# A change to a kernel

A Trainium2 kernel in Tile. Each change is traced through the code before it is run; then its result is given, and at the end why.

## The inputs

From the reference program:

~~~python
D_MODEL = 1024
BATCH = 1
SEQ = 256
DEPTH = 2
HEAD_DIM = 64
N_HEADS_A = 8
N_KV_A = 2
HPG_A = N_HEADS_A // N_KV_A
N_HEADS_B = 8
N_HEADS = N_HEADS_A + N_HEADS_B
WIDTH_A = N_HEADS_A * HEAD_DIM
WIDTH_B = N_HEADS_B * HEAD_DIM
MIX_WIDTH = WIDTH_A + WIDTH_B
KV_A = N_KV_A * HEAD_DIM
IN_SPLITS = (WIDTH_A, KV_A, KV_A, KV_A, KV_A, KV_A, KV_A, N_HEADS_A * 3, WIDTH_B, WIDTH_B, WIDTH_B)
IN_WIDTH = sum(IN_SPLITS)
CMP_LEN = 32
CMP_STRIDE = 16
CMP_HIDDEN = 256
SEL_BLOCK = 64
SEL_TOPK = 16
WIN_A = 512
NSA_QBLOCK = 64
DIL_PAIRS = ((128, 1), (512, 4), (2048, 16))
N_BUCKETS = 32
MAX_DISTANCE = 2048
D_FF = 2816
N_EXPERTS = 8
TOP_K = 2
D_FF_EXPERT = 3584
MOE_CHUNK = 256
RMS_EPS = 1e-6
NEG = -1e30
SCALE = HEAD_DIM ** -0.5
kernel_name = 'hymba_nsa_dilated_moe_trunk'
_drawn_inputs = setup_inputs
def setup_inputs(seed: int = 0) -> dict:
    key = jax.random.key(seed)
    k = jax.random.split(key, 24)
    n_dense = (DEPTH + 1) // 2
    n_moe = DEPTH // 2
    def nrm(kk, shape, scale):
        return jax.random.normal(kk, shape, jnp.float32) * scale
    def gain(kk, shape):
        return 1.0 + 0.02 * jax.random.normal(kk, shape, jnp.float32)
    return {
        'x': nrm(k[0], (BATCH, SEQ, D_MODEL), 1.0),
        'rel_bias': nrm(k[1], (N_BUCKETS, N_HEADS), 0.5),
        'attn_norm': gain(k[2], (DEPTH, D_MODEL)),
        'w_in': nrm(k[3], (DEPTH, D_MODEL, IN_WIDTH), D_MODEL ** -0.5),
        'nsa_q_norm': gain(k[4], (DEPTH, HEAD_DIM)),
        'nsa_k_norm': gain(k[5], (DEPTH, 3, HEAD_DIM)),
        'cmp_pos': nrm(k[6], (DEPTH, 2, CMP_LEN, HEAD_DIM), 0.1),
        'cmp_w1': nrm(k[7], (DEPTH, 2, CMP_LEN * HEAD_DIM, CMP_HIDDEN), (CMP_LEN * HEAD_DIM) ** -0.5),
        'cmp_b1': nrm(k[8], (DEPTH, 2, CMP_HIDDEN), 0.01),
        'cmp_w2': nrm(k[9], (DEPTH, 2, CMP_HIDDEN, HEAD_DIM), CMP_HIDDEN ** -0.5),
        'dil_q_norm': gain(k[10], (DEPTH, HEAD_DIM)),
        'dil_k_norm': gain(k[11], (DEPTH, HEAD_DIM)),
        'out_norm': gain(k[12], (DEPTH, MIX_WIDTH)),
        'w_out': nrm(k[13], (DEPTH, MIX_WIDTH, D_MODEL), MIX_WIDTH ** -0.5),
        'ffn_norm': gain(k[14], (DEPTH, D_MODEL)),
        'ffn_w_gate': nrm(k[15], (n_dense, D_MODEL, D_FF), D_MODEL ** -0.5),
        'ffn_w_up': nrm(k[16], (n_dense, D_MODEL, D_FF), D_MODEL ** -0.5),
        'ffn_w_down': nrm(k[17], (n_dense, D_FF, D_MODEL), D_FF ** -0.5),
        'router_w': nrm(k[18], (n_moe, D_MODEL, N_EXPERTS), D_MODEL ** -0.5),
        'exp_w_gate': nrm(k[19], (n_moe, N_EXPERTS, D_MODEL, D_FF_EXPERT), D_MODEL ** -0.5),
        'exp_w_up': nrm(k[20], (n_moe, N_EXPERTS, D_MODEL, D_FF_EXPERT), D_MODEL ** -0.5),
        'exp_w_down': nrm(k[21], (n_moe, N_EXPERTS, D_FF_EXPERT, D_MODEL), D_FF_EXPERT ** -0.5),
    }
def setup_inputs(seed=0):
    import zlib
    import numpy as np
    out = dict(_drawn_inputs(seed))
    spreads = {}
    factors = {'nsa_k_norm': 3.559, 'cmp_b1': 3.361, 'dil_q_norm': 2.712, 'dil_k_norm': 3.335}
    for name, (base, spread) in spreads.items():
        noise = np.random.default_rng([zlib.crc32(name.encode()), seed]).standard_normal(out[name].shape)
        drawn = base * np.exp(spread * noise) if base else spread * noise
        out[name] = jnp.asarray(drawn.astype(out[name].dtype))
    for name, factor in factors.items():
        out[name] = (out[name] * factor).astype(out[name].dtype)
    return out
~~~

## The kernel

This version passes the check below. Parts that the changes do not touch are left out, as marked.

~~~python
import math
from contextlib import ExitStack
import numpy as np
import concourse.bass as bass
import concourse.tile as tile
from concourse import mybir
from concourse._compat import with_exitstack
F32 = mybir.dt.float32
F32R = mybir.dt.float32r
BF16 = mybir.dt.bfloat16
I32 = mybir.dt.int32
U32 = mybir.dt.uint32
# ... lines 13 to 17 left out
S = 256
NT = 2
D = 1024
KD = 8
L = 2
HD = 64
DFF = 2816
KFF = DFF // 128
NE = 8
FE = 3584
EPS = 1e-6
BIG = 1e30
NCMP = 15
W_A = 1304
GELU_C = math.sqrt(2.0 / math.pi)
C_ID, C_TRI, C_IOTA, C_BDM, C_VALID, C_END = 0, 128, 256, 386, 394, 396
R_AN, R_FN, R_ON, R_POS, R_B1, R_END = 0, 16, 32, 48, 112, 120
W1_AFTER = 0
MM, TR, ACC = 3, 2, 2
COMPRESS_FIRST = False
# ... lines 38 to 44 stand in the diff
        self.nc, self.specs, self.plain = nc, specs, plain
        self.raw_pool, self.part_pool = raw_pool, part_pool
        self.n_raw, self.n_part = n_raw, n_part
        self.raw = {}
        self.spare = {}
        self.ready = []
        self.loaded = self.used = 0
    def load(self, upto):
        while self.loaded < min(upto, len(self.specs)):
            src, nk, w = self.specs[self.loaded]
            if self.loaded in self.spare:
                t = self.raw_pool.tile([128, 2048], F32, name="raw", tag=self.spare[self.loaded])
            else:
                t = self.raw_pool.tile([128, 2048], F32, name="raw", tag="raw", bufs=self.n_raw)
            self.nc.sync.dma_start(out=t[:, :nk * w].rearrange("p (k w) -> p k w", w=w), in_=src)
            self.raw[self.loaded] = t
            self.loaded += 1
    def take_raw(self, i):
        self.load(i + 1)
        _, nk, w = self.specs[i]
        return self.raw.pop(i)[:, :nk * w].rearrange("p (k w) -> p k w", w=w)
    def next_raw(self):
# ... lines 67 to 69 left out
        _, nk, w = self.specs[self.used]
        self.used += 1
        return raw, nk, w
# ... lines 73 to 75 left out
    def take(self):
        raw, nk, w = self.next_raw()
        out = []
        step = max(1, 1024 // w // 2 * 2)
        for k in range(0, nk, step):
            m = min(step, nk - k)
            src = raw[:, k:k + m, :].rearrange("p k w -> p (k w)")
            hi = self.part_pool.tile([128, 1024], F32R, name="whi", tag="whi", bufs=self.n_part)
            lo = self.part_pool.tile([128, 1024], F32R, name="wlo", tag="wlo", bufs=self.n_part)
            self.parts(src, hi[:, :m * w], lo[:, :m * w])
            out += [(hi[:, i * w:(i + 1) * w], lo[:, i * w:(i + 1) * w]) for i in range(m)]
        return out
class Flow:
# ... lines 89 to 93 left out
    def hi(self):
        ws = self.ws
        if ws.used < len(ws.specs):
            raw, nk, w = ws.next_raw()
            src = raw.rearrange("p k w -> p (k w)")
            hi = self.pool.tile([128, 2048], F32R, name="whi", tag="ehi", bufs=N_HI)
            ws.nc.scalar.activation(hi, src, AF.Copy)
            self.his.append((src, hi, nk, w))
    def lo(self):
        if self.his:
            src, hi, nk, w = self.his.pop(0)
            lo = self.pool.tile([128, 2048], F32R, name="wlo", tag="elo", bufs=N_LO)
            self.ws.nc.vector.tensor_tensor(out=lo, in0=src, in1=hi.bitcast(F32), op=ALU.subtract)
            self.full.append([(hi[:, i * w:(i + 1) * w], lo[:, i * w:(i + 1) * w]) for i in range(nk)])
            self.freed += 1
            self.ws.load(self.freed + self.deep)
    def take(self):
        return self.full.pop(0)
@with_exitstack
def trunk_kernel(ctx: ExitStack, tc: tile.TileContext, T: dict, out: bass.AP):
# ... lines 114 to 116 left out
    main = ctx.enter_context(tc.tile_pool(name="main", bufs=1))
    ps = ctx.enter_context(tc.tile_pool(name="ps", bufs=2, space=PSUM))
    dram = ctx.enter_context(tc.tile_pool(name="dram", bufs=1, space=DRAM))
    def bank(tag, bufs, name):
        return ps.tile([128, 512], F32, name=name, tag=tag, bufs=bufs)
    def mm_bank(name):
        return bank("mm", MM, name)
    def tr_bank(name):
        return bank("tr", TR, name)
    def cmp_bank(name):
        return bank("cmp", 1, name)
    def acc_bank(name):
        return bank("acc", ACC, name)
    BANKS_A = (tr_bank,)
    BANKS_B = (tr_bank, cmp_bank)
    specs, plain, w1_at = [], set(), []
    def cols(w, k0, nk, c0, cw):
        specs.append((w[k0 * 128:(k0 + nk) * 128, c0:c0 + cw].rearrange("(k p) f -> p k f", p=128), nk, cw))
    def rows(w, r0, nk):
        specs.append((w[r0 * 128:(r0 + nk) * 128, :].rearrange("(k p) f -> p k f", p=128), nk, D))
# ... lines 137 to 143 stand in the diff
            cols(w, 0, 4, c0, cw)
            cols(w, 4, 4, c0, cw)
        for i, (c0, cw) in enumerate(B_CHUNKS):
            cols(w, 0, 4, W_A + c0, cw)
            cols(w, 4, 4, W_A + c0, cw)
            if i == W1_AFTER:
                w1_at.append(len(specs))
                for q in range(2):
                    for v in range(2):
                        cols(T["cmp_w1"][l, v], q * 8, 8, 0, 256)
                        plain.add(len(specs) - 1)
        w = T["w_out"][l]
        for k0 in (0, 4):
            for c0 in (0, 512):
                cols(w, k0, 4, c0, 512)
        if l % 2 == 0:
            for c0, cw in FFN_CHUNKS:
                for w in (T["ffn_w_gate"][l // 2], T["ffn_w_up"][l // 2]):
                    cols(w, 0, 4, c0, cw)
                    cols(w, 4, 4, c0, cw)
            for c0 in (0, 512):
                for k0 in range(0, KFF, 4):
                    cols(T["ffn_w_down"][l // 2], k0, min(4, KFF - k0), c0, 512)
        else:
            seq = [(e, c) for e in range(NE) for c in range(len(MOE_CHUNKS))]
            first = len(specs)
# ... lines 170 to 185 stand in the diff
    sp.dma_start(out=vec0, in_=T["attn_norm"].rearrange("l (k p) -> (l k) p", p=128))
    cc = const.tile([128, C_END], F32, name="cc")
    sp.dma_start(out=cc, in_=T["c_pack"])
    for c in range(2):
        for t in range(NT):
            f = slice(c * 512, (c + 1) * 512)
            sp.dma_start(out=h[t][:, f], in_=T["x"][0, t * 128:(t + 1) * 128, f])
        ws.load(c + 1)
    ws.load(4)
    ident = cc[:, C_ID:C_ID + 128]
    tri = cc[:, C_TRI:C_TRI + 128]
    iota = cc[:, C_IOTA:C_IOTA + NE]
    slot = cc[:, C_IOTA + 1:C_IOTA + 129]
    bdm = cc[:, C_BDM:C_BDM + 8]
    valid = cc[:, C_VALID:C_VALID + 1]
    def columns(vec, name):
        n = vec.shape[0]
        b = tr_bank(name)
        pe.transpose(b[:, :n], vec, ident[:n, :n])
# ... lines 205 to 211 left out
    def gain(row, l, k):
        return column(row + l * KD + k)
    def late_constants():
        vec1 = const.tile([R_END - R_FN, 128], F32, name="vec1")
        for row, end, v in ((R_FN, R_ON, T["ffn_norm"].rearrange("l (k p) -> (l k) p", p=128)),
                            (R_ON, R_POS, T["out_norm"].rearrange("l (k p) -> (l k) p", p=128)),
                            (R_POS, R_B1, T["cmp_pos"].rearrange("l v (q r) d -> (l v q) (r d)", r=2)),
                            (R_B1, R_END, T["cmp_b1"].rearrange("l v (u p) -> (l v u) p", p=128))):
# ... lines 220 to 222 left out
        for r in range(2):
            pool.dma_start(out=vec2[0:2, r], in_=T["nsa_q_norm"])
            pool.dma_start(out=vec2[2:8, r], in_=T["nsa_k_norm"].rearrange("l b d -> (l b) d"))
            pool.dma_start(out=vec2[8:10, r], in_=T["dil_q_norm"])
            pool.dma_start(out=vec2[10:12, r], in_=T["dil_k_norm"])
        relb = const.tile([32, 16], F32, name="relb")
        pool.dma_start(out=relb, in_=T["rel_bias"])
        w2 = const.tile([128, L * 2, 2, HD], F32, name="w2")
        pool.dma_start(out=w2, in_=T["cmp_w2"].rearrange("l v (u p) d -> p (l v) u d", p=128))
        wr = const.tile([128, KD, NE], F32, name="wr")
        pool.dma_start(out=wr, in_=T["router_w"][0].rearrange("(k p) e -> p k e", p=128))
        tv2 = tr_bank("tv2")
        pe.transpose(tv2[:, :12], vec2.rearrange("p r d -> p (r d)"), ident[:12, :12])
# ... lines 236 to 238 left out
        dve.tensor_scalar(out=qg, in0=hg, scalar1=-(HD ** -0.5), scalar2=None, op0=ALU.mult)
# ... lines 240 to 242 left out
    before = const.tile([128, 128], BF16, name="before")
    dve.tensor_copy(before, tri)
    scr = dram.tile([16, 512], F32, name="scr")
    def bias_rows(apool):
        oh = apool.tile([32, 512], F32, name="oh", tag="ns", bufs=2)
        pool.dma_start(out=oh, in_=T["c_onehot"])
        cn = apool.tile([16, 512], F32, name="cn", tag="ns", bufs=2)
        pool.dma_start(out=cn, in_=T["c_neg"])
# ... lines 251 to 253 left out
        dve.scalar_tensor_tensor(out=rv, in0=b[0:16, :], scalar=-1.0, in1=cn, op0=ALU.mult, op1=ALU.add)
        sp.dma_start(out=scr, in_=rv)
    def rsqrt(ms, shape, name):
        y = main.tile(shape, F32, name=f"y_{name}", tag="rs_y_" + name, bufs=2)
        w = main.tile(shape, F32, name=f"w_{name}", tag="rs_w_" + name)
        ish = main.tile(shape, I32, name=f"i_{name}", tag="rs_i_" + name)
        dve.tensor_single_scalar(out=ish, in_=ms.bitcast(I32), scalar=1, op=ALU.logical_shift_right)
        dve.tensor_scalar(out=y.bitcast(I32), in0=ish, scalar1=-1.0, scalar2=float(0x5f3759df),
                          op0=ALU.mult, op1=ALU.add)
        for _ in range(3):
            dve.tensor_tensor(out=w, in0=y, in1=y, op=ALU.mult)
            dve.scalar_tensor_tensor(out=w, in0=w, scalar=-0.5, in1=ms, op0=ALU.mult, op1=ALU.mult)
            dve.scalar_tensor_tensor(out=y, in0=w, scalar=1.5, in1=y, op0=ALU.add, op1=ALU.mult)
        return y
    def mean_eps(ss, shape, n, name):
        ms = main.tile(shape, F32, name=f"ms_{name}", tag="rs_m_" + name, bufs=2)
        dve.tensor_scalar(out=ms, in0=ss, scalar1=1.0 / n, scalar2=EPS, op0=ALU.mult, op1=ALU.add)
        return ms
    def row_rstd(src, n, name):
        ss = main.tile([128, NT], F32, name="ss", tag="ss_" + name, bufs=2)
        for t in range(NT):
            junk = main.tile([128, D], BF16, name="junk", tag="junk")
            act.activation(junk[:, :n], src[t], AF.Square, accum_out=ss[:, t:t + 1])
        return rsqrt(mean_eps(ss, [128, NT], n, name), [128, NT], name)
    def split_psum(hi, lo, src, scale=None):
        if scale is None:
            act.activation(hi, src, AF.Copy)
            dve.tensor_tensor(out=lo, in0=src, in1=hi.bitcast(F32), op=ALU.subtract)
        else:
            act.activation(hi, src, AF.Copy, scale=scale)
            dve.scalar_tensor_tensor(out=lo, in0=src, scalar=scale, in1=hi.bitcast(F32),
                                     op0=ALU.mult, op1=ALU.subtract)
    def transpose_split(src, row, l, hi, lo, ks):
        for i in range(0, len(ks), 2):
            b = tr_bank("ut").rearrange("p (k t) -> p k t", k=2)
            for j in range(2):
                c = (i + j) * 128
                for t in range(NT):
                    pe.transpose(b[:, j, t * 128:(t + 1) * 128], src[t][:, c:c + 128], ident)
            for j in range(2):
                split_psum(hi[:, i + j, :], lo[:, i + j, :], b[:, j, :], gain(row, l, ks[i + j]))
    def lift(row, l, c0, cw, hi, lo):
        ks = range(c0 // 128, (c0 + cw) // 128)
        k = slice(ks[0], ks[-1] + 1)
        transpose_split([h[t][:, c0:c0 + cw] for t in range(NT)], row, l, hi[:, k, :], lo[:, k, :], ks)
    def turn_h(c0, cw, ht):
        for k in range(c0 // 128, (c0 + cw) // 128, 2):
            b = tr_bank("ut")
            for j in range(2):
                for t in range(NT):
                    pe.transpose(b[:, j * S + t * 128:j * S + (t + 1) * 128], h[t][:, (k + j) * 128:(k + j + 1) * 128],
                                 ident)
            dst = ht[:, k:k + 2, :].rearrange("p k t -> p (k t)")
# ... lines 307 to 310 left out
    def residual(c0, cw, y, scale=None):
        for t in range(NT):
            f = h[t][:, c0:c0 + cw]
            if scale is None:
                dve.tensor_tensor(out=f, in0=y[t], in1=f, op=ALU.add)
            else:
                dve.scalar_tensor_tensor(out=f, in0=y[t], scalar=scale[:, t:t + 1], in1=f, op0=ALU.mult, op1=ALU.add)
    def parts():
        hi = main.tile([128, KD, S], F32R, name="uhi", tag="uhi")
        lo = main.tile([128, KD, S], F32R, name="ulo", tag="ulo")
# ... lines 321 to 323 left out
    def out_banks(bank, cw):
        if cw == 512:
            return [bank("y") for _ in range(NT)]
        b = bank("y")
        return [b[:, t * cw:(t + 1) * cw] for t in range(NT)]
    def product3(dst, xh, xl, wh, wl, first, last):
        pe.matmul(dst, xh, wh, start=first, stop=False)
        pe.matmul(dst, xl, wh, start=False, stop=False)
        pe.matmul(dst, xh, wl, start=False, stop=last)
    def dense(dst, hi, lo, cw):
        for half in range(2):
            for k, (wh, wl) in enumerate(ws.take(), half * 4):
                for t in range(NT):
                    c = slice(t * 128, (t + 1) * 128)
                    product3(dst[t][:, :cw], hi[:, k, c], lo[:, k, c], wh, wl, k == 0, k == KD - 1)
    def attention(l, apool, hi, lo, following):
        ta = [main.tile([128, 4, 384], F32, name=f"ta{g}", tag=f"x{g}") for g in range(2)]
        tb = main.tile([128, 8, 256], F32, name="tb", tag="x3")
# ... lines 342 to 351 left out
        def back_to_front(tbl, hd, x0, n, step=1):
            last = tbl.shape[-1] - 1 - x0
            return tbl[:, hd, last:(last - n * step if last >= n * step else None):-step]
        rs = row_rstd(h, D, "h")
        qv = main.tile([128, 2, NT, 512], F32, name="qv", tag="x7")
        qa, vb = qv[:, 0], qv[:, 1]
        pa = main.tile([128, NT, W_A - 512], F32, name="pa", tag="x6")
        pb = main.tile([128, NT, 1024], F32, name="pb", tag="x5")
        def project(c0, cw, off=0):
            dst = [mm_bank("pj") for _ in range(NT)]
            dense(dst, hi, lo, cw)
            return dst
        def evacuate(dst, pj, c0, cw):
            for t in range(NT):
                act.activation(pj[:, t, c0:c0 + cw], dst[t][:, :cw], AF.Copy, scale=rs[:, t:t + 1])
        def head_rstd(src, n, name, scale=None):
            ss = apool.tile([128, NT, n], F32, name="hss", tag="hss_" + name)
            for t in range(NT):
                sq = apool.tile([128, 512], F32, name="sq", tag="sq", bufs=SQ)
                for i, v in enumerate(src[t]):
                    w = v.shape[-1]
                    act.activation(sq[:, i * w:(i + 1) * w], v, AF.Square,
                                   scale=1.0 if scale is None else scale[:, t:t + 1])
                dve.tensor_reduce(out=ss[:, t, :], in_=sq[:, :n * HD].rearrange("p (n d) -> p n d", d=HD),
                                  axis=AX.X, op=ALU.add)
            r = rsqrt(mean_eps(ss, [128, NT, n], HD, name), [128, NT, n], name)
            if scale is not None:
                dve.tensor_tensor(out=r, in0=r, in1=scale.unsqueeze(2).to_broadcast([128, NT, n]), op=ALU.mult)
            return r
        def norm_heads(dst, pj, c0, name, paired=False):
            r = head_rstd([[dst[t]] for t in range(NT)], 8, name, rs)
            for t in range(NT):
                o = pj[:, t, c0:c0 + 512]
                if paired:
                    dve.tensor_tensor(out=o.rearrange("p (i g d) -> p g i d", g=2, d=HD),
                                      in0=dst[t].rearrange("p (g i d) -> p g i d", g=2, d=HD),
                                      in1=r[:, t, :].rearrange("p (g i) -> p g i", g=2).unsqueeze(3)
                                      .to_broadcast([128, 2, 4, HD]), op=ALU.mult)
                else:
                    dve.tensor_tensor(out=o.rearrange("p (i d) -> p i d", d=HD),
                                      in0=dst[t].rearrange("p (i d) -> p i d", d=HD),
                                      in1=r[:, t, :].unsqueeze(2).to_broadcast([128, 8, HD]), op=ALU.mult)
        def norm_keys():
            k = [[pa[:, t, 256:384], pa[:, t, 512:640]] for t in range(NT)]
            r = head_rstd(k, 4, "ka")
            for t in range(NT):
                for i in range(2):
                    v = k[t][i].rearrange("p (n d) -> p n d", d=HD)
                    dve.tensor_tensor(out=v, in0=v, in1=r[:, t, 2 * i:2 * i + 2].unsqueeze(2)
                                      .to_broadcast([128, 2, HD]), op=ALU.mult)
        def heads_t(dst, pj, c0, n, scale):
            for i in range(0, n, 2):
                m = min(2, n - i)
                b = tr_bank("ht")
                for j in range(m):
                    for t in range(NT):
                        c = c0 + (i + j) * 128
                        pe.transpose(b[:, j * S + t * 128:j * S + (t + 1) * 128], pj[:, t, c:c + 128], ident)
                if isinstance(dst, tuple):
                    hi, lo = [d[:, i:i + m, :].rearrange("p i t -> p (i t)") for d in dst]
                    split_psum(hi, lo, b[:, :m * S], scale)
                else:
                    act.activation(dst[:, i:i + m, :].rearrange("p i t -> p (i t)"), b[:, :m * S], AF.Copy, scale=scale)
        def branch(units, t, scores, vpj, tbl, banks):
# ... lines 416 to 418 left out
            def front(u, k):
# ... lines 420 to 423 left out
                for i, (hd, _, _, den) in enumerate(u):
                    c = slice(i * J, (i + 1) * J)
                    dve.tensor_tensor_reduce(ns[:, c], b[:, c], back_to_front(tbl[hd // 4], hd % 4, x0, J), 1.0, 3.0e38,
                                             ALU.add, ALU.min, mn[:, i:i + 1])
# ... lines 428 to 445 left out
            for k, u in enumerate(units):
                _, ns = front(u, k)
# ... lines 448 to 600 left out
        def group_b(ob):
            qkt = main.tile([128, 8, S], F32, name="qktb", tag="x4")
# ... lines 603 to 605 left out
            for t in range(NT):
# ... lines 607 to 610 left out
                def scores(b, u):
                    for i, (hd, _, _, _) in enumerate(u):
# ... lines 613 to 621 left out
                dve.tensor_tensor(out=ob[:, t, :].rearrange("p (i d) -> p i d", d=HD),
                                  in0=o.rearrange("p (i d) -> p i d", d=HD),
                                  in1=rd.unsqueeze(2).to_broadcast([128, 8, HD]), op=ALU.mult)
        def w_out(oh, ol, scale, banks, after=None):
            for c in range(2):
                w = ws.take()
                for g0, cw in column_groups(c, after is not None):
                    y = out_banks(banks[c], cw)
                    g = slice(g0, g0 + cw)
                    for t in range(NT):
                        s = slice(t * 128, (t + 1) * 128)
                        for k, (wh, wl) in enumerate(w):
                            product3(y[t], oh[:, k, s], ol[:, k, s], wh[:, g], wl[:, g], k == 0, k == 3)
                    residual(c * 512 + g0, cw, y, scale)
# ... lines 636 to 644 left out
        po = main.tile([128, 8, S], F32R, name="po", tag="uhi")
# ... lines 646 to 649 left out
        pob = main.tile([128, 8, S], F32R, name="pob", tag="x4")
        transpose_split([ob[:, t, :] for t in range(NT)], R_ON, l, pob[:, 0:4], pob[:, 4:8], range(4, 8))
        w_out(po[:, 0:4], po[:, 4:8], ra, (mm_bank, mm_bank))
        rb = row_rstd([ob[:, t, :] for t in range(NT)], 512, "ob")
        nxt, after = following()
        w_out(pob[:, 0:4], pob[:, 4:8], rb, (mm_bank, acc_bank), after)
        return nxt
    def ffn(l, hi, lo):
        rs = row_rstd(h, D, "h")
        th, tl = [[main.tile([128, 8, S], F32R, name=name, tag=f"x{x0 + i}") for i in range(3)]
                  for name, x0 in (("th", 1), ("tl", 4))]
        def turn(c0, cw, hc):
            for f in range(0, cw // 128, 2):
                b = tr_bank("fT")
                for j in range(2):
                    for t in range(NT):
                        pe.transpose(b[:, j * S + t * 128:j * S + (t + 1) * 128],
                                     hc[:, t, (f + j) * 128:(f + j + 1) * 128], ident)
                i, k = divmod(c0 // 128 + f, 8)
                split_psum(th[i][:, k:k + 2, :].rearrange("p k t -> p (k t)"),
                           tl[i][:, k:k + 2, :].rearrange("p k t -> p (k t)"), b)
        for i, (c0, cw) in enumerate(FFN_CHUNKS):
            gh = main.tile([128, 2, NT, 512], F32, name="gh", tag=("x0", "x7")[i % 2])
            sg, hc = gh[:, 0], gh[:, 1]
            gb = [mm_bank("fg") for _ in range(NT)]
            dense(gb, hi, lo, cw)
            for t in range(NT):
                act.activation(sg[:, t, :cw], gb[t][:, :cw], AF.Silu, scale=rs[:, t:t + 1])
            ub = [acc_bank("fu") for _ in range(NT)]
            dense(ub, hi, lo, cw)
            for t in range(NT):
                dve.scalar_tensor_tensor(out=hc[:, t, :cw], in0=ub[t][:, :cw], scalar=rs[:, t:t + 1],
                                         in1=sg[:, t, :cw], op0=ALU.mult, op1=ALU.mult)
            turn(c0, cw, hc)
        hi, lo = parts()
        for c, bank in enumerate((mm_bank, acc_bank)):
            y = [bank("y") for _ in range(NT)]
            for k in range(KFF):
                if k % 4 == 0:
                    w = ws.take()
# ... lines 690 to 695 left out
    def moe(l, mpool, ht, hg):
        wg = mpool.tile([128, KD, NE], F32, name="wg")
        dve.tensor_tensor(out=wg, in0=wr, in1=column(R_FN + l * KD, KD).unsqueeze(2).to_broadcast([128, KD, NE]), op=ALU.mult)
        lb = [mm_bank("lg")[:, 0:NE] for _ in range(NT)]
        for k in range(KD):
            for t in range(NT):
                pe.matmul(lb[t], ht[:, k, t * 128:(t + 1) * 128], wg[:, k, :], start=(k == 0), stop=(k == KD - 1))
        mx = mpool.tile([128, NT, 8], F32, name="mx")
        ix = mpool.tile([128, NT, 8], U32, name="ix")
# ... lines 705 to 707 left out
        fx = mpool.tile([128, NT, 8], F32, name="fx")
        dve.tensor_copy(fx, ix)
        ie = iota.unsqueeze(1).to_broadcast([128, NT, NE])
        def per_expert(v):
            return v.unsqueeze(2).to_broadcast([128, NT, NE])
        one = [mpool.tile([128, NT, NE], F32, name=f"one{i}") for i in range(2)]
        sel = mpool.tile([128, NT, NE], BF16, name="sel")
        for i in range(2):
            dve.tensor_tensor(out=one[i], in0=ie, in1=per_expert(fx[:, :, i]), op=ALU.is_equal)
        dve.tensor_tensor(out=sel, in0=one[0], in1=one[1], op=ALU.add)
        rb = tr_bank("rk")
        pe.matmul(rb[:, 0:NE], before, sel[:, 0, :], start=True, stop=True)
        pe.matmul(rb[:, NE:2 * NE], ones, sel[:, 0, :], start=True, stop=False)
        pe.matmul(rb[:, NE:2 * NE], before, sel[:, 1, :], start=False, stop=True)
        pos = mpool.tile([128, NT, NE], F32, name="pos")
        dve.scalar_tensor_tensor(out=pos, in0=rb[:, 0:2 * NE].rearrange("p (t e) -> p t e", t=NT), scalar=1.0, in1=sel,
                                 op0=ALU.add, op1=ALU.mult)
        cb = tr_bank("count")
        for t in range(NT):
            pe.matmul(cb[:, 0:NE], ones, sel[:, t, :], start=(t == 0), stop=(t == NT - 1))
        few = mpool.tile([128, NE], F32, name="few")
        dve.tensor_scalar(out=few, in0=cb[:, 0:NE], scalar1=64.0, scalar2=None, op0=ALU.is_le)
        number = mpool.tile([128, NE], I32, name="number")
        dve.tensor_copy(number, cb[:, 0:NE])
        most = mpool.tile([128, 1], F32, name="most")
        dve.tensor_reduce(out=most, in_=cb[:, 0:NE], axis=AX.X, op=ALU.max)
# ... lines 734 to 736 left out
        both = mpool.tile([128, 128], F32, name="both")
        for i in range(2):
            dve.tensor_tensor(out=both[:, i * 64:(i + 1) * 64], in0=ident[:, 0:64], in1=ident[:, 64:128], op=ALU.add)
        rs = row_rstd(h, D, "h")
        def slots(e):
            so = mpool.tile([128, NT, 128], F32, name="so", tag="so", bufs=2)
            own = so[:, 0, :]
            dve.scalar_tensor_tensor(out=own, in0=again, scalar=few[:, e:e + 1], in1=slot, op0=ALU.mult, op1=ALU.add)
# ... lines 745 to 747 left out
            x = main.tile([128, KD, 2, 128], F32R, name="xe", tag=("ulo", "uhi")[e % 2])
            held[e] = [so, x]
        def gather(e, k):
            so, x = held[e][:2]
            b = tr_bank("ga")
            for j in range(4):
                f = slice((k + j) * 128, (k + j + 1) * 128)
                for t in range(NT):
                    pe.matmul(b[:, j * 128:(j + 1) * 128], hg[:, t, f], so[:, t, :], start=(t == 0), stop=(t == NT - 1))
            return x[:, k:k + 4], b
        def upper(x, b):
            act.activation(x[:, :, 0, :], b.rearrange("p (k t) -> p k t", k=4), AF.Copy)
        def lower(x, b):
            dve.tensor_tensor(out=x[:, :, 1, :], in0=b.rearrange("p (k t) -> p k t", k=4),
                              in1=x[:, :, 0, :].bitcast(F32), op=ALU.subtract)
        def rstd_of(e):
            so = held[e][0]
            b = tr_bank("rl")
            for t in range(NT):
                pe.matmul(b[:, 0:1], so[:, t, :], rs[:, t:t + 1], start=(t == 0), stop=(t == NT - 1))
            rl = mpool.tile([128, 1], F32, name="rl", tag="rl", bufs=2)
            dve.tensor_copy(rl, b[:, 0:1])
            held[e] += rl, pe.value_load(number[0:1, e:e + 1], min_val=0, max_val=S)
        held = {}
        slots(0)
        for k in (0, 4):
            x = gather(0, k)
            upper(*x)
            lower(*x)
        rstd_of(0)
        gt = mpool.tile([128, 2, NT], F32, name="gt")
        dve.tensor_tensor(out=gt[:, 1, :], in0=mx[:, :, 1], in1=mx[:, :, 0], op=ALU.subtract)
        dve.tensor_tensor(out=gt[:, 1, :], in0=gt[:, 1, :], in1=rs, op=ALU.mult)
        act.activation(gt[:, 1, :], gt[:, 1, :], AF.Exp)
        dve.tensor_scalar(out=gt[:, 0, :], in0=gt[:, 1, :], scalar1=1.0, scalar2=None, op0=ALU.add)
        dve.reciprocal(out=gt[:, 0, :], in_=gt[:, 0, :])
        dve.tensor_tensor(out=gt[:, 1, :], in0=gt[:, 1, :], in1=gt[:, 0, :], op=ALU.mult)
        gte = mpool.tile([128, NT, NE], F32, name="gte")
        for i in range(2):
            dve.tensor_tensor(out=one[i], in0=one[i], in1=per_expert(gt[:, i, :]), op=ALU.mult)
        dve.tensor_tensor(out=gte, in0=one[0], in1=one[1], op=ALU.add)
        def place(e):
            so = held[e][0]
            b = tr_bank("pl")
            for t in range(NT):
                pe.transpose(b[:, t * 128:(t + 1) * 128], so[:, t, :], ident)
            for t in range(NT):
                pe.matmul(b[:, 256:257], so[:, t, :], gte[:, t, e:e + 1], start=(t == 0), stop=(t == NT - 1))
            st = mpool.tile([128, S], F32R, name="st", tag="st", bufs=3)
            act.activation(st, b[:, 0:256], AF.Copy)
            gs = mpool.tile([128, 1], F32, name="gs", tag="gs", bufs=2)
            dve.tensor_copy(gs, b[:, 256:257])
            return st, gs
        flag = mpool.tile([128, 1], I32, name="flag")
        dve.tensor_scalar(out=flag, in0=most, scalar1=-128.0, scalar2=0.0, op0=ALU.add, op1=ALU.max)
        over = nc.values_load(flag[0:1, 0:1], min_val=0, max_val=128)
        acc = [mpool.tile([128, D], F32, name=f"acc{t}") for t in range(NT)]
# ... lines 805 to 807 left out
            with cond.Else():
                few()
        HI, LO, MIX = slice(0, 128), slice(128, 256), slice(64, 192)
        def terms(e, x, mix, steps):
            x = x.rearrange("p k i t -> p k (i t)")
            def many():
                for b, k, wh, wl, first, last in steps:
                    product3(b, x[:, k, HI], x[:, k, LO], wh, wl, first, last)
            def few():
                for b, k, wh, wl, first, last in steps:
                    pe.matmul(b, x[:, k, MIX], wh, start=first, stop=False)
                    pe.matmul(b, x[:, k, MIX], wl, start=False, stop=last)
            if mix:
# ... lines 821 to 842 stand in the diff
                if lower:
                    dve.scalar_tensor_tensor(out=yhl[:, 1, f], in0=y[n], scalar=gs, in1=yhl[:, 0, f].bitcast(F32),
                                             op0=ALU.mult, op1=ALU.subtract)
                else:
                    act.activation(yhl[:, 0, f], y[n], AF.Copy, scale=gs)
        def scatter(c, t, first, pair):
            f = slice(c * 512, (c + 1) * 512)
            b = tr_bank("scat")
            for i, (st, yhl) in enumerate(pair):
                for j in range(2):
                    pe.matmul(b, st[:, t * 128:(t + 1) * 128], yhl[:, j, f], start=(i + j == 0), stop=(i + j == 2))
            return t, f, first, b
        def gain_of(t, f, first, b):
            dve.tensor_tensor(out=acc[t][:, f], in0=(h if first else acc)[t][:, f], in1=b, op=ALU.add)
        last = len(MOE_CHUNKS) - 1
        seq = [(e, c) for e in range(NE) for c in range(len(MOE_CHUNKS))]
        left, pair = [], []
        flow = Flow(ws, mpool, DEEP)
        with tc.manual_schedule():
            prev = None
            for _ in range(N_HI):
# ... lines 864 to 914 stand in the diff
                        weigh(gs, y, yhl, False)
                        weigh(gs, y, yhl, True)
                        pair[-1] = st, yhl
                        if pe_ % 2:
# ... lines 919 to 935 stand in the diff
        def store():
            for n in range(2):
                for t in range(NT):
                    f = slice(n * 512, (n + 1) * 512)
                    sp.dma_start(out=out[0, t * 128:(t + 1) * 128, f], in_=acc[t][:, f])
        store()
        with tc.If(over > 0):
            beyond(l, mpool, acc, pos, gte, rs)
            store()
    def beyond(l, mpool, acc, pos, gte, rs):
        pg = mpool.tile([128, 2, NT, NE], F32, name="pg")
        dve.tensor_scalar(out=pg[:, 0], in0=pos, scalar1=-128.0, scalar2=None, op0=ALU.add)
        dve.tensor_copy(pg[:, 1], gte)
        keep = dram.tile([128, 2 * NT, NE], F32, name="keep")
        sp.dma_start(out=keep, in_=pg.rearrange("p a t e -> p (a t) e"))
        def piece(src, nk, w):
            t = main.tile([128, 2048], F32, name="raw", tag="raw", bufs=N_RAW).rearrange("p (k w) -> p k w", w=w)
            sp.dma_start(out=t, in_=src.rearrange("e (k p) f -> p (e k) f", p=128))
            return t
        with tc.For_i(0, NE, 1) as e:
            es = bass.ds(e, 1)
            c = mpool.tile([128, 2 * NT, 1], F32, name="bc", tag="bc")
            sp.dma_start(out=c, in_=keep[:, :, es])
            so = mpool.tile([128, NT, 128], F32, name="bso", tag="so", bufs=2)
            for t in range(NT):
                dve.tensor_scalar(out=so[:, t, :], in0=slot, scalar1=c[:, t, :], scalar2=None, op0=ALU.is_equal)
            b = tr_bank("bq")
            for i in range(2):
                for t in range(NT):
                    pe.matmul(b[:, i:i + 1], so[:, t, :], c[:, NT + t, :] if i == 0 else rs[:, t:t + 1],
                              start=(t == 0), stop=(t == NT - 1))
            gs = mpool.tile([128, 2], F32, name="bgs", tag="rl", bufs=2)
            dve.tensor_copy(gs, b[:, 0:2])
            x = main.tile([128, KD, 128], F32, name="bx", tag="uhi")
            for k in range(KD):
                b = tr_bank("bg")
                f = slice(k * 128, (k + 1) * 128)
                for t in range(NT):
# ... lines 974 to 980 stand in the diff
                    b = mm_bank("bgu")
                    for half in range(2):
                        wt = piece(T[w][l // 2, es, half * 512:(half + 1) * 512, f], 4, 512)
                        for kk in range(4):
                            k = half * 4 + kk
                            pe.matmul(b, x[:, k, :], wt[:, kk, :], start=(k == 0), stop=(k == KD - 1))
                    gu.append(b)
                sg = mpool.tile([128, 512], F32, name="bsg", tag="esg")
                act.activation(sg, gu[0], AF.Silu, scale=gs[:, 1:2])
                hc = sg
                dve.scalar_tensor_tensor(out=hc, in0=gu[1], scalar=gs[:, 1:2], in1=sg, op0=ALU.mult, op1=ALU.mult)
# ... lines 992 to 998 stand in the diff
                    wt = piece(T["exp_w_down"][l // 2, es, r0:r0 + 256, :], 2, D)
                    for kk in range(2):
# ... lines 1001 to 1007 stand in the diff
            st = mpool.tile([128, S], F32, name="bst", tag="st", bufs=3)
            act.activation(st, b[:, 0:256], AF.Copy)
            for m in range(2):
                f = slice(m * 512, (m + 1) * 512)
                ys = mpool.tile([128, 512], F32, name="bys", tag="esg")
                act.activation(ys, y[m], AF.Copy, scale=gs[:, 0:1])
                for t in range(NT):
                    b = tr_bank("bs")
                    pe.matmul(b, st[:, t * 128:(t + 1) * 128], ys, start=True, stop=True)
                    dve.tensor_tensor(out=acc[t][:, f], in0=acc[t][:, f], in1=b, op=ALU.add)
    hi, lo = parts()
    for c in range(2):
        lift(R_AN, 0, c * 512, 512, hi, lo)
    hg, qg, relb, w2, wr = late_constants()
    for l in range(L):
        def to_ffn():
            hi, lo = parts()
            return (hi, lo), lambda c0, cw: lift(R_FN, l, c0, cw, hi, lo)
        def to_moe():
            ht = main.tile([128, KD, S], F32, name="ht", tag="uhi")
            row = main.tile([128, D], F32, name="row", tag="x1")
            v = T["ffn_norm"][l]
            sp.dma_start(out=row, in_=bass.AP(tensor=v.tensor, offset=v.offset, ap=[[0, 128], [1, D]]))
            hg = main.tile([128, NT, D], F32, name="hg_rows", tag="x0")
            def after(c0, cw):
                turn_h(c0, cw, ht)
                f = slice(c0, c0 + cw)
                for t in range(NT):
                    dve.tensor_tensor(out=hg[:, t, f], in0=h[t][:, f], in1=row[:, f], op=ALU.mult)
            return (ht, hg), after
        with tc.tile_pool(name=f"attn{l}", bufs=1) as apool:
# ... lines 1039 to 1043 left out
        else:
            parts_scope.close()
            with tc.tile_pool(name=f"moe{l}", bufs=1) as mpool:
                moe(l, mpool, *nxt)
# ... lines 1048 to 1066 left out
_INS = ['x', 'rel_bias', 'attn_norm', 'w_in', 'nsa_q_norm', 'nsa_k_norm', 'cmp_pos', 'cmp_w1', 'cmp_b1', 'cmp_w2',
        'dil_q_norm', 'dil_k_norm', 'out_norm', 'w_out', 'ffn_norm', 'ffn_w_gate', 'ffn_w_up', 'ffn_w_down',
        'router_w', 'exp_w_gate', 'exp_w_up', 'exp_w_down']
_OUTS = [((1, S, D), 'float32')]
def kernel(**inputs):
# ... lines 1072 to 1085 left out
    for i, (shape, dtype) in enumerate(_OUTS):
# ... lines 1087 to 1093 left out
~~~

## The check

Each version is built for the chip and then run in the instruction-level simulator with its race detector on. The run must end, and the outputs must be finite and agree with the reference within bounds. A version can fail by a data race, a semaphore race, a deadlock, NaN or inf, wrong values, a read of memory that it has not written, or a refusal by the build. The simulator fills memory that was never written with NaN and refuses most reads of bytes that still belong to an earlier tile. Tile gives a tile its slot at its first write; tiles of one tag take their slots in the order in which the code first writes them, while other ready work may be reordered; a deadlock over slots is found when the kernel is built.

## Change 1, to the kernel above

~~~diff
--- before.py
+++ after.py
@@ -38,7 +38,7 @@
 SQ = 2
 PER = 1
 N_RAW, N_PART = 4, 5
-DEEP = N_RAW + 5
+DEEP = N_RAW + 4
 N_HI, N_LO = 4, 3
 class Weights:
     def __init__(self, nc, specs, plain, raw_pool, part_pool, n_raw, n_part):
@@ -137,7 +137,7 @@
     A_CHUNKS = [(512, 512), (1024, 280), (0, 512)]
     B_CHUNKS = [(512, 512), (0, 512), (1024, 512)]
     FFN_CHUNKS = [(c, min(512, DFF - c)) for c in range(0, DFF, 512)]
-    MOE_CHUNKS = [(c, 512) for c in range(0, FE, 512)]
+    MOE_CHUNKS = [(c, min(1024, FE - c)) for c in range(0, FE, 1024)]
     for l in range(L):
         w = T["w_in"][l]
         for c0, cw in A_CHUNKS:
@@ -170,16 +170,18 @@
             for i in range(len(seq) + 1):
                 if i < len(seq):
                     e, c = seq[i]
+                    c0, cw = MOE_CHUNKS[c]
                     for w in (T["exp_w_gate"][l // 2, e], T["exp_w_up"][l // 2, e]):
-                        cols(w, 0, 4, c * 512, 512)
-                        cols(w, 4, 4, c * 512, 512)
+                        for k0 in range(0, KD, 2048 // cw):
+                            cols(w, k0, 2048 // cw, c0, cw)
                 if i > 0:
                     pe_, pc = seq[i - 1]
-                    for r0 in (0, 2):
-                        rows(T["exp_w_down"][l // 2, pe_], pc * 4 + r0, 2)
+                    c0, cw = MOE_CHUNKS[pc]
+                    for r0 in range(c0 // 128, (c0 + cw) // 128, 2):
+                        rows(T["exp_w_down"][l // 2, pe_], r0, 2)
     parts_scope = ExitStack()
     ws = Weights(nc, specs, plain, main, parts_scope.enter_context(tc.tile_pool(name="parts", bufs=1)), N_RAW, N_PART)
-    later = ("x6", "x5", "x3", "x7", "x4")
+    later = ("x6", "x5", "x3", "x7")
     ws.spare = {i: later[(i - first) % DEEP - N_RAW] for i in range(first, len(specs)) if (i - first) % DEEP >= N_RAW}
     h = [main.tile([128, D], F32, name=f"h{t}") for t in range(NT)]
     vec0 = const.tile([R_FN, 128], F32, name="vec0")
@@ -821,22 +823,24 @@
                 by_number(e, many, few)
             else:
                 many()
-        def up(e, x, b, half, mix):
-            terms(e, x, mix, [(b, k, wh, wl, k == 0, k == KD - 1) for k, (wh, wl) in enumerate(flow.take(), half * 4)])
-        def down(e, c, ht, y, half):
-            terms(e, ht, True, [(y[n], half * 2 + i, wh[:, n * 512:(n + 1) * 512], wl[:, n * 512:(n + 1) * 512],
-                                 c + half + i == 0, c == len(MOE_CHUNKS) - 1 and half + i == 2)
-                                for i, (wh, wl) in enumerate(flow.take()) for n in range(2)])
-        def turn(e, hc):
+        def up(e, x, bs, k0, mix):
+            terms(e, x, mix, [(b, k, wh[:, n * 512:(n + 1) * 512], wl[:, n * 512:(n + 1) * 512], k == 0, k == KD - 1)
+                              for k, (wh, wl) in enumerate(flow.take(), k0) for n, b in enumerate(bs)])
+        def down(e, c, ht, y, k0):
+            nb = MOE_CHUNKS[c][1] // 128
+            terms(e, ht, True, [(y[n], k, wh[:, n * 512:(n + 1) * 512], wl[:, n * 512:(n + 1) * 512],
+                                 c + k == 0, c == len(MOE_CHUNKS) - 1 and k == nb - 1)
+                                for k, (wh, wl) in enumerate(flow.take(), k0) for n in range(2)])
+        def turn(e, hc, ht, i):
             b = tr_bank("eT")
             def many():
                 for f in range(4):
-                    pe.transpose(b[:, f * 128:(f + 1) * 128], hc[:, f * 128:(f + 1) * 128], ident)
+                    pe.transpose(b[:, f * 128:(f + 1) * 128], hc[:, i, f * 128:(f + 1) * 128], ident)
             def few():
                 for f in range(4):
-                    pe.matmul(b[:, f * 128:(f + 1) * 128], hc[:, f * 128:(f + 1) * 128], both, start=True, stop=True)
+                    pe.matmul(b[:, f * 128:(f + 1) * 128], hc[:, i, f * 128:(f + 1) * 128], both, start=True, stop=True)
             by_number(e, many, few)
-            return mpool.tile([128, 4, 2, 128], F32R, name="eth", tag="eth"), b
+            return ht[:, i * 4:(i + 1) * 4], b
         def weigh(gs, y, yhl, lower):
             for n in range(2):
                 f = slice(n * 512, (n + 1) * 512)
@@ -864,51 +868,63 @@
                 flow.hi()
             for _ in range(N_LO):
                 flow.lo()
+            def parts_on():
+                flow.hi()
+                flow.lo()
+            def turned(e, c, hc):
+                ht = main.tile([128, 8, 2, 128], F32R, name="eth", tag="x4")
+                work = [turn(e, hc, ht, i) for i in range(MOE_CHUNKS[c][1] // 512)]
+                for w in work:
+                    upper(*w)
+                parts_on()
+                for w in work:
+                    lower(*w)
+                return ht
             for step in seq + [None]:
                 e, c = step or (NE, 0)
                 if step:
                     _, x, rl, _ = held[e]
-                    b = mm_bank("eg")
-                    up(e, x, b, 0, False)
-                    flow.hi()
-                    flow.lo()
-                    up(e, x, b, 1, False)
-                    sg = mpool.tile([128, 512], F32, name="esg", tag="esg")
-                    act.activation(sg, b, AF.Silu, scale=rl)
-                    add = scatter(*left.pop(0)) if left else None
-                    flow.hi()
-                    flow.lo()
-                    if add:
-                        gain_of(*add)
-                    b = mm_bank("eu")
-                    up(e, x, b, 0, True)
-                    flow.hi()
-                    flow.lo()
-                    up(e, x, b, 1, True)
-                    dve.scalar_tensor_tensor(out=sg, in0=b, scalar=rl, in1=sg, op0=ALU.mult, op1=ALU.mult)
-                    flow.hi()
-                    flow.lo()
+                    cw = MOE_CHUNKS[c][1]
+                    nb, nk = cw // 512, 2048 // cw
+                    g = [mm_bank("eg") for _ in range(nb)]
+                    sg = mpool.tile([128, 2, 512], F32, name="esg", tag="esg")
+                    add = None
+                    for k0 in range(0, KD, nk):
+                        up(e, x, g, k0, False)
+                        if k0 + nk == KD:
+                            for n in range(nb):
+                                act.activation(sg[:, n], g[n], AF.Silu, scale=rl)
+                        if k0 == nk and left:
+                            add = scatter(*left.pop(0))
+                        parts_on()
+                        if add:
+                            gain_of(*add)
+                            add = None
+                    u = [mm_bank("eu")] + [cmp_bank("eu") for _ in range(nb - 1)]
+                    for k0 in range(0, KD, nk):
+                        up(e, x, u, k0, True)
+                        if k0 + nk == KD:
+                            for n in range(nb):
+                                dve.scalar_tensor_tensor(out=sg[:, n], in0=u[n], scalar=rl, in1=sg[:, n],
+                                                         op0=ALU.mult, op1=ALU.mult)
+                        parts_on()
                 if prev:
                     pe_, pc, ht = prev
                     if pc == 0:
                         y = [acc_bank("ey") for _ in range(2)]
-                    down(pe_, pc, ht, y, 0)
-                    flow.hi()
-                    flow.lo()
-                    g = None
-                    if step and e + 1 < NE and c in (3, 4):
-                        g = gather(e + 1, (c - 3) * 4)
-                    down(pe_, pc, ht, y, 1)
+                    pnb = MOE_CHUNKS[pc][1] // 128
+                    for k0 in range(0, pnb, 2):
+                        down(pe_, pc, ht, y, k0)
+                        ga = None
+                        if k0 == 0 and step and e + 1 < NE and c in (2, 3):
+                            ga = gather(e + 1, (c - 2) * 4)
+                            upper(*ga)
+                        if k0 + 2 < pnb:
+                            parts_on()
+                        if ga:
+                            lower(*ga)
                     if step:
-                        ht, b = turn(e, sg)
-                        upper(ht, b)
-                    flow.hi()
-                    flow.lo()
-                    if step:
-                        lower(ht, b)
-                    if g:
-                        upper(*g)
-                        lower(*g)
+                        ht = turned(e, c, sg)
                     if pc == last:
                         st, gs = pair[-1]
                         yhl = main.tile([128, 2, D], F32R, name="yhl", tag=f"x{1 + pe_ % 2}")
@@ -919,17 +935,15 @@
                             left.extend((n, t, pe_ == 1, pair) for n in range(2) for t in range(NT))
                             pair = []
                 elif step:
-                    ht, b = turn(e, sg)
-                    upper(ht, b)
-                    lower(ht, b)
+                    ht = turned(e, c, sg)
                 if step:
                     prev = e, c, ht
                     if c == 1:
                         pair.append(place(e))
                     if e + 1 < NE:
-                        if c == 2:
+                        if c == 1:
                             slots(e + 1)
-                        if c == 5:
+                        if c == 3:
                             rstd_of(e + 1)
             while left:
                 gain_of(*scatter(*left.pop(0)))
@@ -974,7 +988,7 @@
                     pe.matmul(b[:, 0:128], h[t][:, f], so[:, t, :], start=(t == 0), stop=(t == NT - 1))
                 act.activation(x[:, k, :], b[:, 0:128], AF.Copy, scale=gain(R_FN, l, k))
             y = [acc_bank("by") for _ in range(2)]
-            for n in range(len(MOE_CHUNKS)):
+            for n in range(FE // 512):
                 f = slice(n * 512, (n + 1) * 512)
                 gu = []
                 for w in ("exp_w_gate", "exp_w_up"):
@@ -992,7 +1006,7 @@
                 b = tr_bank("bT")
                 for j in range(4):
                     pe.transpose(b[:, j * 128:(j + 1) * 128], hc[:, j * 128:(j + 1) * 128], ident)
-                ht = mpool.tile([128, 512], F32, name="bht", tag="eth")
+                ht = main.tile([128, 512], F32, name="bht", tag="x4")
                 act.activation(ht, b, AF.Copy)
                 for half in range(2):
                     r0 = n * 512 + half * 256
@@ -1001,7 +1015,7 @@
                         k = half * 2 + kk
                         for m in range(2):
                             pe.matmul(y[m], ht[:, k * 128:(k + 1) * 128], wt[:, kk, m * 512:(m + 1) * 512],
-                                      start=(n + k == 0), stop=(n == len(MOE_CHUNKS) - 1 and k == 3))
+                                      start=(n + k == 0), stop=(n == FE // 512 - 1 and k == 3))
             b = tr_bank("bp")
             for t in range(NT):
                 pe.transpose(b[:, t * 128:(t + 1) * 128], so[:, t, :], ident)
~~~

### Trace

1. The hunks in order.
   - `DEEP` goes from 9 to 8.
   - `MOE_CHUNKS` becomes (0,1024), (1024,1024), (2048,1024), (3072,512), so `last` is 3.
   - Weight specs: gate and up use blocks of `2048 // cw` k-tiles, down uses pairs of rows per chunk. `later` loses `x4`.
   - `up`, `down` and `turn` take lists of banks and a slice of `ht`.
   - The loop gains `parts_on` and `turned`; `eth` moves to `main` tag `x4`; `esg` becomes `[128, 2, 512]`; `eu` takes a `cmp` bank; `slots`, `gather` and `rstd_of` move to c = 1, 2/3 and 3.
   - `beyond`: `FE // 512` loops, and `bht` moves to `x4`.

2. Spec order against takes. A 1024 chunk lists 4 gate blocks (2 x 1024 = 2048 columns each), 4 up blocks, then the previous chunk's down pairs. The loop takes gate at k0 = 0,2,4,6, up likewise, then `range(0, pnb, 2)` downs: 4 for pnb = 8, 2 for pnb = 4. For the 512 chunk nk = 4, giving 2 and 2. Order and shapes agree, and `rows(..., r0, 2)` stays `[128,2,1024]`.

3. Raw slots. With `DEEP = 8` and `N_RAW = 4`, residues 4 to 7 index `later[0..3]`, four entries. The index stays in range, and `x4` is no longer a raw slot, so `eth` may own it.

4. `x4` with one buffer. `eth` is 8 x 2 x 128 x 4 = 8192 bytes, the same as `pob` under that tag. `turned` for chunk c follows all `down` calls of the previous chunk, so its write waits only on earlier matmuls. The old `ht` has no later reader. `esg` grows by 2 KiB while the `mpool` `eth` of 4 KiB leaves, so the space sum need not be formed.

5. PSUM count: MM 3, TR 2, ACC 2 and `cmp` 1 make 8 banks. `g` takes two mm banks, `u[0]` the third, `u[1]` the cmp bank. The next step's `g` reuses banks whose readers came earlier in code. `u[1]` waits on the previous step's DVE read, which is also earlier. Each `start=(k == 0)` opens one group per bank.

6. Accumulation in `down`: start at `c + k == 0` only for chunk 0, k 0; stop at chunk 3, k 3. Each `y[n]` has its own bank. In `up`, `x` for the next expert is filled by `gather` at c = 2 (k 0..3) and c = 3 (k 4..7), both before expert e+1 begins. `slots(e + 1)` at c = 1 makes the tile and `held` entry before that; `rstd_of` at c = 3 supplies `rl`.

7. Balance of parts against takes. Prefetch makes 4 `hi` (`N_HI = 4`) and 3 `lo` (`N_LO = 3`), so both tags are full. In step (0,0) each of the 8 takes is followed by one `parts_on`: hi 12, lo 11, taken 8. Then `elif step: ht = turned(e, c, sg)` runs, and `turned` holds another `parts_on()`. The removed code there was only `turn`, `upper`, `lower`. This extra call has no take to pay for it: it writes hi 13 in the slot of hi 9 and lo 12 in the slot of lo 9, both unread, since take 9 is the next step's first gate block.

8. Is that alone a cycle? In code order ACT waits at hi 13 and DVE at lo 12 for PE's take 9. PE's next work after `turn` is the gate of (0,1), using mm banks already free and parts 9 already made. With separate engine queues PE can go on, so this place alone need not stop. The surplus of one persists, however: later steps are balanced, because the last down's part is the one in `turned`.

9. Does any place put PE work between `turned` and the next take that depends on DVE work behind the stalled `lo`? Step (0,1): 8 gate and up takes, 4 downs, so 20 taken in all. Before `turned` lo stands at 3 + 9 + 11 = 23. `work` calls `turn` twice (1024 / 512), and both results sit in `tr` banks, with `TR = 2`. `upper` reads each on ACT. Then `parts_on` issues hi 25 (slot of hi 21) and lo 24 (slot of lo 21). Only after that does `lower` read the two `tr` banks on DVE. Take 21 is the first gate block of step (0,2).

10. After `turned`, still in step (0,1), `if c == 1: pair.append(place(e))` calls `tr_bank("pl")` and its PE transposes write it. Both tr slots are held until the `lower` reads. The chain: PE at `place` waits for a tr slot; that waits for DVE's `lower`; DVE is held at lo 24, which needs lo 21 released; lo 21 is released by take 21's matmuls; those come after `place` on PE. The ring closes. VectorE's queue is strict FIFO and MATMULs stay in program order per the Trainium skill's TensorE page, so nothing at run time breaks it.

11. Could reordering at build break it? `with tc.manual_schedule():` encloses the loop, and its name and the hand placement of every `hi` and `lo` indicate that the written order is kept. Its implementation is not printed. If ready work could move, take 21 might precede `place`, which is the residual way to a pass.

12. Other stalls. A `scatter` bank waits for `gain_of` behind `parts_on`, but the next PE work is a take without a tr bank, so it advances. `ga` is followed directly by the next `down`: the same answer. At c = 3 `turned` holds only one tr bank, and the `ga` bank was released before, so `rstd_of` gets a slot. Only `place` at c = 1 is trapped.

13. `beyond`: `FE // 512 = 7` keeps its old trip count, and `bht` is 2 KiB in `x4` with its writer `act.activation(ht, b, AF.Copy)` before the matmuls. No fault appears there.

14. Weighing: values, specs and banks agree, and no unordered access turned up. The fault found is the unpaid `parts_on` in the first step, which makes the part tags overbooked by one, and at c = 1 of expert 0 it meets two held tr banks and `place`. The forecast is a deadlock, probably found at the build.

Verdict before the run: it deadlocks (chance of passing: 21 in 100).

### Result

The version deadlocked.

~~~text
DeadlockException: Deadlock detected!
Tile pl_5444 (needed by I-5445, InstMatmult from kernel.py::795) is waiting for a slot of tag 'tr' of pool 'ps' (bufs=2); all of that tag's slots are held by eT_5414, eT_5424.
Tile wlo_5438 (needed by I-5439, InstTensorTensor from kernel.py::106) is waiting for a slot of tag 'elo' of pool 'moe1' (bufs=3); all of that tag's slots are held by wlo_5334, wlo_5361, wlo_5388.
Tile whi_5436 (needed by I-5437, InstActivation from kernel.py::100) is waiting for a slot of tag 'ehi' of pool 'moe1' (bufs=4); all of that tag's slots are held by whi_5303, whi_5332, whi_5359, whi_5386.
Tile raw_5440 (needed by I-5441, InstDMACopy from kernel.py::59) is waiting for a slot of tag 'x7' of pool 'main' (bufs=1); all of that tag's slots are held by raw_5195.
If the tiles on a line above must be live at the same time, raise bufs= for their tag or give some of them another tag.
  line 1103, in kernel: with _tile.TileContext(nc) as tc:
~~~

## Trying a fix

Steps 7 and 10 found this: wlo_5438 and whi_5436 are the overbooked parts, eT_5414 and eT_5424 the tr slots, and pl_5444 is `place`. raw_5440 on x7 is the refill queued behind that `lo`. The repair must omit only the unpaid first call.

~~~diff
--- before.py
+++ after.py
@@ -877,5 +877,6 @@
                 for w in work:
                     upper(*w)
-                parts_on()
+                if prev:
+                    parts_on()
                 for w in work:
                     lower(*w)
~~~

At (0,0) `prev` is None, so lo stands at 11 after 8 takes; at (0,1) `turned` makes lo 23 into the slot of lo 20, already taken. Its `lower` reads can then free both tr banks for `place`. Later takes stay matched. The patch adds no tile. The risks left are an unformed space total or a wrong value that the deadlock hid; the banks, the st slots and the x4 reuse recount cleanly. Chance of passing: 86 in 100.

The patched version passed the check.

The patched version passed; no run was made on a chip. The run confirms that `if prev:` cures the cycle and keeps the wider chunks, giving up only a part made early. "The repair must omit only the unpaid first call" is too strong: running the `lower` loop before `parts_on()` would also open this ring, since `place` would then get its bank before the part stalls. That was not run.

## Why change 1 failed

A part tag has room for a fixed lead over the takes, set by `bufs=N_HI` and `bufs=N_LO` in the code; once that lead is full, each further part waits for one more take. The later steps make one part for each take, so a surplus of one is carried along. It stops the kernel where the release of a bank stands behind the waiting part and PE needs that bank before its next take; in step (0,0) the second condition is missing. Before the change, the `elif step:` branch called only `turn`, `upper` and `lower`, so the first step made no unpaid part.

On a chip. The build stops while the instructions are being ordered, so no program exists and nothing reaches a chip.

The trace in hindsight. Steps 7, 9 and 10 decided it; steps 9 and 10 hold, and so does the count in step 7: the surplus call, the recounted parts and takes, and the ring through `place`.

Step 7 is false in "both unread": hi 9 had been read by lo 9's subtraction, `in1=hi.bitcast(F32)`; only its take was outstanding. The count is unaffected.

Step 11 rested on a guess that `manual_schedule` keeps the written order; its code is not printed. The result settles that no reordering broke the ring. Step 12's finding that only `place` at c = 1 is trapped is not tested beyond that place: the build stopped there, and the patched version has no surplus part.

To carry over. When hand-scheduled production is moved into a helper that several branches call, count parts made against parts taken on each branch, the first trip included. Then check whether a surplus producer stands ahead of the release of a bank that work before the next take needs.
